# A change to a kernel

A Trainium2 kernel in raw Bass. Each change is traced through the code before it is run; then its result is given, and at the end why.

## The inputs

From the reference program:

~~~python
D_MODEL = 2048
BATCH = 1
SEQ = 256
DEPTH = 1
D_MIX = D_MODEL
D_RNN = D_MIX // 2
RNN_BLOCKS = 16
RNN_BLOCK = D_RNN // RNN_BLOCKS
CONV_WIDTH = 4
LRU_C = 8.0
MLA_HEADS = 8
QK_NOPE = 128
QK_ROPE = 64
V_HEAD = 128
D_ATT = MLA_HEADS * V_HEAD
Q_LORA = 512
KV_LORA = 512
ROPE_THETA = 10000.0
Q_BLOCK = 128
EPS = 1e-6
IN_SPLITS = (D_RNN, D_RNN, Q_LORA, KV_LORA, QK_ROPE, D_ATT)
D_IN = D_RNN + D_RNN + Q_LORA + KV_LORA + QK_ROPE + D_ATT
ADA_SCALE = 0.5
DEPTH_2 = 2
CHUNK = 64
N_A_LAYERS = DEPTH_2 // 2
N_B_LAYERS = DEPTH_2 - N_A_LAYERS
HEAD_DIM = 128
A_HEADS = D_MODEL // (2 * HEAD_DIM)
A_QK_WIDTH = A_HEADS * 2 * HEAD_DIM
A_V_WIDTH = A_HEADS * 2 * HEAD_DIM
B_HEADS = D_MODEL // HEAD_DIM
B_WIDTH = B_HEADS * HEAD_DIM
ROT_DIM = HEAD_DIM // 4
ROPE_THETA_2 = 500000.0
D_FF = 256 * ((8 * D_MODEL // 3 + 255) // 256)
CONV_WIDTH_2 = 3
_drawn_inputs = setup_inputs
def setup_inputs(seed=0):
    out = dict(first_inputs(seed))
    for name, value in second_inputs(seed + 1).items():
        if name != "x":
            out[name + "_2"] = value
    return out
def setup_inputs(seed=0):
    import zlib
    import numpy as np
    out = dict(_drawn_inputs(seed))
    spreads = {}
    factors = {'conv_b': 4.911,
     'b_rg_a': 25.26,
     'b_rg_x': 8.0,
     'q_a_norm': 8.0,
     'kv_a_norm': 8.0,
     'q_norm_nope': 8.0,
     'q_norm_rope': 8.0,
     'k_norm_nope': 8.0,
     'k_norm_rope': 8.0,
     'ffn_norm_g_2': 3.305,
     'a_q_norm_g_2': 3.837,
     'a_k_norm_g_2': 4.109,
     'a_lambda_k2_2': 44.482,
     'a_subln_g_2': 3.412,
     'kv_norm_g_2': 16.426,
     'ffn_conv_b_2': 8.0}
    for name, (base, spread) in spreads.items():
        noise = np.random.default_rng([zlib.crc32(name.encode()), seed]).standard_normal(out[name].shape)
        drawn = base * np.exp(spread * noise) if base else spread * noise
        out[name] = __import__('jax').numpy.asarray(drawn.astype(out[name].dtype))
    for name, factor in factors.items():
        out[name] = (out[name] * factor).astype(out[name].dtype)
    return out
~~~

## The kernel

This version passes the check below. Parts that the changes do not touch are left out, as marked.

~~~python
from contextlib import ExitStack, contextmanager
import numpy as np
import concourse.bass as bass
from concourse import mybir
F32 = mybir.dt.float32
F32R = mybir.dt.float32r
BF16 = mybir.dt.bfloat16
I32 = mybir.dt.int32
ALU = mybir.AluOpType
ACT = mybir.ActivationFunctionType
AX_X = mybir.AxisListType.X
LN_EXP = "natural_log_exp_and_others"
P = 128
TOK = 256
D = 2048
KT = D // P
# ... lines 17 to 43 left out
RING = 4
# ... lines 45 to 103 left out
    block = lambda n: out[:, n * P:(n + 1) * P]
    k, m = np.arange(P)[:, None], np.arange(P)[None, :]
    block(C_IDENT)[:] = k == m
    block(C_ONES64)[:] = k // ROPE == m // ROPE
    half = ROPE // 2
    same = k // ROPE == m // ROPE
    block(C_TURN)[:] = same * ((k % ROPE == m % ROPE - half) * 1.0 - (k % ROPE == m % ROPE + half))
    block(C_TRI)[:] = k >= m
    block(C_CAUSAL)[:] = np.where(k >= m, 0.0, MASKED)
    block(C_CHUNK)[:] = np.where(k // 64 >= m // 64, 0.0, MASKED)
    block(C_CAP)[:] = np.where(k < m, -MASKED, MASKED)
    block(C_STRICT)[:] = k < m
    f = np.arange(0, ROPE, 2, dtype=np.float32) / np.float32(ROPE)
    inv1 = np.float32(1.0) / np.power(np.float32(10000.0), f, dtype=np.float32)
    f = -np.arange(0, ROT, 2, dtype=np.float32) / np.float32(ROT)
    inv2 = np.power(np.float32(500000.0), f, dtype=np.float32)
    out[:, C_COLS * P] = np.tile(inv1, P // len(inv1))
    out[:, C_COLS * P + 1] = np.tile(np.concatenate([-inv2, inv2]), P // ROT)
    return out
class Tally:
    def __init__(self, sem):
        self.sem, self.n, self.turn, self.per = sem, 0, None, 0
    def now(self):
        return self.n if self.turn is None else self.turn * self.per + self.n
    def next(self, k=1):
        self.n += k
        return self.sem, self.now()
    def one(self):
        self.n += 1
        return self.sem, 1
SEMAPHORES = [
    "const_in", "vec_in", "x_in", "pos_in", "rgw_in",
    "hi_ready", "unit_used", "acc_read",
    "sq_ready", "sums_ready", "sums_read", "rs_ready",
    "split_me", "hi_out", "lo_out",
    "scores_ready", "scores_read", "turned_ready", "turned_read", "mixed_ready", "mixed_read",
    "heads_out", "probs_out", "conv_out", "max_ready", "weights_ready", "angle_ready", "table_ready",
    "for_act", "for_dve", "res_ready", "c_in", "cols_ready",
    "squares_summed", "turn_in", "out_squares", "gate_used", "gate_summed", "dve_step", "act_step", "store0", "store1",
    "breaks_ready", "breaks_high", "stream_turned", "stream_rows", "rows_summed", "rows_out"]
class Tallies:
    def __init__(self, sems):
        (self.const_in, self.vec_in, self.x_in, self.pos_in, self.rgw_in,
         self.hi_ready, self.unit_used, self.acc_read,
         self.sq_ready, self.sums_ready, self.sums_read, self.rs_ready,
         self.split_me, self.hi_out, self.lo_out,
         self.scores_ready, self.scores_read, self.turned_ready, self.turned_read,
         self.mixed_ready, self.mixed_read,
         self.heads_out, self.probs_out, self.conv_out, self.max_ready, self.weights_ready, self.angle_ready,
         self.table_ready, self.for_act, self.for_dve, self.res_ready, self.c_in, self.cols_ready,
         self.squares_summed, self.turn_in, self.out_squares, self.gate_used, self.gate_summed,
         self.dve_step, self.act_step, self.store0, self.store1, self.breaks_ready, self.breaks_high,
         self.stream_turned, self.stream_rows, self.rows_summed, self.rows_out, *slots) = [Tally(s) for s in sems]
        self.raw_in, self.unit_split = slots[:RING], slots[RING:]
        self.all = [self.const_in, self.vec_in, self.x_in, self.pos_in, self.rgw_in,
                    self.hi_ready, self.unit_used, self.acc_read,
                    self.sq_ready, self.sums_ready, self.sums_read, self.rs_ready,
                    self.split_me, self.hi_out, self.lo_out,
                    self.scores_ready, self.scores_read, self.turned_ready, self.turned_read,
                    self.mixed_ready, self.mixed_read,
                    self.heads_out, self.probs_out, self.conv_out, self.max_ready, self.weights_ready, self.angle_ready,
                    self.table_ready, self.for_act, self.for_dve, self.res_ready, self.c_in,
                    self.cols_ready, self.squares_summed, self.turn_in, self.out_squares,
                    self.gate_used, self.gate_summed, self.dve_step, self.act_step, self.store0, self.store1, self.breaks_ready, self.breaks_high,
                    self.stream_turned, self.stream_rows, self.rows_summed, self.rows_out, *slots]
    @contextmanager
    def turns(self, eng, count, **per):
        names = SEMAPHORES + [f"{name}{s}" for name in ("raw_in", "unit_split") for s in range(RING)]
        with eng.Fori(0, count) as i:
            start = [t.n for t in self.all]
            for t, name in zip(self.all, names):
                t.turn, t.per = i, per.get(name, 0)
            yield i
            moved = {name: t.n - n for name, t, n in zip(names, self.all, start) if t.n != n}
            assert moved == {k: v for k, v in per.items() if v}, f"a turn moves {moved}"
            for t, n in zip(self.all, start):
                t.n, t.turn = n + t.per * count, None
def splits(units):
    return {f"unit_split{s}": units // RING for s in range(RING)}
FIRST_SEMAPHORES = (
# ... lines 184 to 190 stand in the diff
    def __init__(self, sems):
        (self.zeroed, self.ada_used, self.mod_ready, self.mod_read, self.xm_ready, self.half_out, self.half_added, self.lora_read, self.w1_used,
# ... lines 193 to 199 stand in the diff
def ada_on_tensor(n):
    return n % KT >= ADA_SHARED.get(n // KT, KT)
def ada_taken(n):
    mine = ada_on_tensor(n)
    return sum(1 for m in range(n + 1) if ada_on_tensor(m) == mine)
N_VECTORS = len(VEC_ROWS) - 1 + 2 + 3 + 1
FIRST_PACK = 6
RES_STAGES = 6
UNIT = 64
FIRST_SLOT = 0
WEIGHTS_STEP, TILES_STEP, MOVING_SHIFT = 0, 64, 16
HALF_PAIR = 2 * UK * 256 + 52
WEIGHTS_SHIFT = 4
SLOT_PAIR = -(-2 * HALF_PAIR // 64) * 64
UNITS = 32 + 96 + 32 + 2 * (2 * 88 + 2 * 48) + 96 + 32
def vector_loads(t):
    for name, rows in VEC_ROWS[1:]:
        at = VEC[name]
        if name in ("q_norm_rope", "k_norm_rope"):
            for e in range(2):
                yield at // P, (at % P, 1, e * ROPE), t[name]
            continue
        src = t[name]
        if name == "conv_w":
            src = src.rearrange("l j (f p) -> (l j f) p", p=P)
        elif len(src.shape) == 1:
            src = src.rearrange("(f p) -> f p", p=P)
        else:
            src = src.rearrange("l (f p) -> (l f) p", p=P)
        yield at // P, (at % P, rows, 0), src
    for first, src in ((VEC_CONV_W, t["ffn_conv_w_2"].rearrange("l j (f p) -> (l j f) p", p=P)),
                       (VEC_CONV_B, t["ffn_conv_b_2"].rearrange("l (f p) -> (l f) p", p=P))):
        done, rows = 0, src.shape[0]
        while done < rows:
            n = min(rows - done, P - (first + done) % P)
            yield (first + done) // P, ((first + done) % P, n, 0), src[done:done + n, :]
            done += n
def program(nc, t, out, consts):
    ctx = ExitStack()
    with ctx:
        sems = [ctx.enter_context(nc.semaphore(n)) for n in SEMAPHORES]
        sems += [ctx.enter_context(nc.semaphore(f"{name}{s}")) for name in ("raw_in", "unit_split") for s in range(RING)]
        first_sems = [ctx.enter_context(nc.semaphore(n)) for n in FIRST_SEMAPHORES]
        def flat(tile):
            return tile.rearrange("p a b -> p (a b)")
        def sb(name, shape, dt=F32):
            return ctx.enter_context(nc.sbuf_tensor(name, [P, *shape], dt))
        def begin_at(name, step):
            skip = (step - nc.sbuf_base) % 256
# ... lines 249 to 255 stand in the diff
        wr = sb("wr", [2, SLOT_PAIR], F32R)
        w1_at = wr_at + SLOT_PAIR * 4 - ONE_SPACE * 2
        w1 = nc.alloc_sbuf_tensor_at("w1", [P, ONE_SPACE], F32, offset=w1_at)
        w1_split = nc.alloc_sbuf_tensor_at("w1_split", [P, ONE_SPACE], F32R, offset=w1_at)
        raw = sb("raw", [RING, UK * 256])
        cst = sb("cst", [C_COLS * P + 2])
        ones = sb("ones", [P])
        epsc, tiny = sb("epsc", [1]), sb("tiny", [1])
        identb = sb("identb", [P], BF16)
        causalb = sb("causalb", [P], BF16)
        chunkb = sb("chunkb", [P], BF16)
        vcol = sb("vcol", [PACKS * P])
        mod = sb("mod", [48])
        cosA, sinA = sb("cosA", [TOK]), sb("sinA", [TOK])
        sp8 = sb("sp8", [3, 8])
        small = sb("small", [48])
        S = [sb(f"S{e}", [2, TOK]) for e in range(2)]
        positions = S[0].bitcast(I32)
        LR = nc.alloc_sbuf_tensor_at("LR", [P, 2, 2, 3 * P], F32R, offset=nc.sbuf_base - 4 * TOK * 4)
        sq = [sb(f"sq{e}", [2, TOK]) for e in range(2)]
        rs = sb("rs", [2, TOK])
        tmp = [sb(f"tmp{e}", [2, TOK]) for e in range(2)]
        YS = GROUP * 2 * TOK * 4
        ARENA = 32 * 1024
        begin_at("slab_gap", TILES_STEP)
        SLAB = YS + 2 * MOVING_SHIFT + ARENA
        slab = ctx.enter_context(nc.sbuf_tensor("slab", [P, SLAB], mybir.dt.uint8))
        base = nc.sbuf_base - SLAB
        begin_at("stream_gap", TILES_STEP)
        stream = sb("stream", [KT * 2 * TOK + 2 * MOVING_SHIFT // 4], F32R)
        xs_at = nc.sbuf_base - KT * 2 * TOK * 4 - 2 * MOVING_SHIFT
        def moving_tiles(tensor, tiles):
            return tensor[:, MOVING_SHIFT // 4:MOVING_SHIFT // 4 + tiles * 2 * TOK].rearrange("p (k n) -> p k n", k=tiles)
        xs = moving_tiles(stream, KT)
        xm = nc.alloc_sbuf_tensor_at("xm", [P, KT, TOK], F32, offset=xs_at)
        xm_low = nc.alloc_sbuf_tensor_at("xm_low", [P, KT, TOK], F32R, offset=xs_at)
        half = nc.alloc_sbuf_tensor_at("half", [P, KT, TOK], F32, offset=xs_at + KT * TOK * 4)
        gate_sum = [None, nc.alloc_sbuf_tensor_at("gate_sum1", [P, GATE_COLS], F32, offset=xs_at + KT * TOK * 4)]
        ys = moving_tiles(nc.alloc_sbuf_tensor_at("ys", [P, GROUP * 2 * TOK + 2 * MOVING_SHIFT // 4], F32R, offset=base), GROUP)
        class Overlay:
            def __init__(self, prefix, start):
                self.prefix, self.at = prefix, start
            def __call__(self, name, shape, dt=F32):
                n = 4 if dt != BF16 else 2
                where = self.at
                self.at += -(-n * int(np.prod(shape)) // 32) * 32
                assert self.at <= base + SLAB, (self.prefix, name, self.at - base)
                return nc.alloc_sbuf_tensor_at(self.prefix + name, [P, *shape], dt, offset=where)
        tail = base + 16 * 2 * TOK * 4 + 2 * MOVING_SHIFT
        aring = nc.alloc_sbuf_tensor_at("aring", [P, ADA_RING, 1024], F32, offset=base)
        qx = nc.alloc_sbuf_tensor_at("qx", [P, LT, TOK], F32, offset=base)
        kvx = nc.alloc_sbuf_tensor_at("kvx", [P, LT, TOK], F32, offset=base + LT * TOK * 4)
        xc = nc.alloc_sbuf_tensor_at("xc", [P, 4, 2, TOK], F32, offset=base + 8 * TOK * 4)
        ri = nc.alloc_sbuf_tensor_at("ri", [P, 4, 2, 2 * TOK], F32, offset=base + 16 * TOK * 4)
        o = Overlay("pro_", tail)
        xrow = o("xrow", [2, D])
        ada = o("ada", [2 * D])
        packs = o("packs", [PACKS, P])
        o = Overlay("one_", tail)
        rgw = o("rgw", [2, 8, P])
        gate_sum[0] = nc.alloc_sbuf_tensor_at("gate_sum0", [P, GATE_COLS], F32, offset=o.at)
        p1 = [o(f"p{e}", [3 * P]) for e in range(2)]
        pT1 = [o(f"pT{e}", [3 * P]) for e in range(2)]
        qn, kn = o("qn", [8, TOK]), o("kn", [8, TOK])
        v1 = o("v", [2, HEADS * V_DIM])
        qpe = o("qpe", [4, TOK])
        ssq = sb("ssq", [2, TOK])
        rx, rxT = sb("rx", [TOK]), sb("rxT", [2])
        kpe = sb("kpe", [TOK])
        cos1, sin1 = sb("cos1", [TOK]), sb("sin1", [TOK])
        xrp = sb("xrp", [2, 3 + TOK])
        ones_r = sb("ones_r", [P], F32R)
        tri_r = sb("tri_r", [P], F32R)
        o = Overlay("two_", tail)
        qA, kA, vA = o("q", [2, TOK]), o("k", [2, TOK]), o("v", [2, TOK])
        pA, wA, wTA = o("p", [2, 3 * P]), o("w", [3 * P]), o("wT", [3 * P])
        oA = o("o", [2, TOK])
        qturn, kturn = o("qturn", [2, TOK]), o("kturn", [2, TOK])
        o = Overlay("three_", tail)
        LB = [o(f"L{e}", [3 * P]) for e in range(2)]
# ... lines 336 to 374 left out
        def _(sp):
            T = Tallies(sems)
# ... lines 377 to 401 left out
            def ada_load(part, r):
# ... lines 403 to 405 left out
                if n >= ADA_RING:
                    m = n - ADA_RING
                    sp.wait_ge((F.ada_product if ada_on_tensor(m) else F.ada_used).sem, ada_taken(m))
# ... lines 409 to 473 left out
            for k in range(12, KT):
                lora_load(k)
            for _ in range(RING):
                gate_load()
            for i in range(4):
                quarter_load(i, 3)
                if i:
                    gate_load()
            for n, (what, g) in enumerate(U_PAIRS):
                if what in ("nope", "rope"):
                    w = t["w_uq"][0].rearrange("(k p) (h e) -> p k h e", p=P, e=NOPE + ROPE)
                else:
                    w = t["w_ukv"][0].rearrange("(k p) (h e) -> p k h e", p=P, e=NOPE + V_DIM)
                per, e0, e1 = {"nope": (2, 0, NOPE), "rope": (4, NOPE, NOPE + ROPE), "knope": (2, 0, NOPE),
                             "v": (2, NOPE, NOPE + V_DIM)}[what]
                one_load(*((lambda n, j=j: unit_tiles(n)[:, :, j * (256 // per):(j + 1) * (256 // per)],
                            w[:, :, per * g + j, e0:e1]) for j in range(per)))
                gate_load()
                if n >= 7:
                    gate_load()
                if n == 6:
                    recurrent_load()
            for i in range(4):
                quarter_load(4 + i, 3)
                for _ in range((2, 2, 0, 0)[i]):
                    gate_load()
            for n in range(N_GA):
                pair_load(GA + 256 * (n // 4), n % 4)
            assert gate_loads[0] == GATE_LOADS
            def output_product(w, row=0, blocks=KT):
                per = 2 * -(-blocks // UK)
                with T.turns(sp, 4, **splits(per)) as i:
                    for e in range(2):
                        pair(w, bass.ds(i * 512 + e * 256, 256), blocks, row)
            def woven_product(w):
                for rows in (range(0, KT - UK, UK), range(KT - UK, KT, UK)):
                    for e in range(2):
                        for k in rows:
                            load((whole, tiles(w, k * P, slice(e * 256, e * 256 + 256))))
                with T.turns(sp, 3, **splits(8)) as i:
                    for e in range(2):
                        pair(w, bass.ds(i * 512 + (512 + e * 256), 256))
            w_out = t["w_out"][0]
            for n in range(8):
                cols = slice(n * 256, (n + 1) * 256)
                pair(w_out, cols)
                if n == 0:
                    for u in range(4):
                        tiles_back = slice(u * UK, (u + 1) * UK)
                        sp.wait_ge(F.w1_used.sem, ONE_UNITS - 3 + u)
                        sp.dma_start(h[:, tiles_back, :], h_kept[:, tiles_back, :]).then_inc(F.h_back.sem, 16)
            def ffn(layer):
                up = t["ffn_w_up_2"][layer]
                for g in range(2):
                    with T.turns(sp, GROUP // 2, **splits(2 * UK)) as i:
                        for e in range(2):
                            for k in range(0, KT, UK):
                                load(*((lambda slot, z=z: whole(slot)[:, :, z * P:(z + 1) * P],
                                        tiles(up, k * P, bass.ds(i * 256 + (z * D_FF + (g * GROUP + e) * P), P)))
                                       for z in range(2)))
                    output_product(t["ffn_w_down_2"][layer], g * GROUP * P, GROUP)
            qkv = t["a_w_qkv_2"][0]
            with T.turns(sp, A_HEADS // 2, **splits(24)) as i:
                for e in range(2):
                    for part in range(3):
                        pair(qkv, bass.ds(i * 512 + (part * D + e * 256), 256))
            woven_product(t["a_w_o_2"][0])
            ffn(0)
            for w, at in ((t["b_w_kv_2"], 0), (t["b_w_kv_2"], D), (t["b_w_q_2"][0], 0)):
                with T.turns(sp, B_HEADS // 4, **splits(8)) as i:
                    for e in range(2):
                        pair(w, bass.ds(i * 512 + (at + e * 256), 256))
            woven_product(t["b_w_o_2"][0])
            ffn(1)
            sp.wait_ge(T.rows_out.sem, 1)
            sp.dma_start(out[0, 0:P, 7 * TOK:8 * TOK], ob[1][:, 0, :]).then_inc(T.store1.sem, 16)
        @block.gpsimd
        def _(pool):
            F = FirstBlock(first_sems)
            for k0, kn in ADA_PARTS:
# ... lines 554 to 559 stand in the diff
            F = FirstBlock(first_sems)
            units, pairs = [FIRST_SLOT], [0]
            def next_acc():
                a = acc[pairs[0] % 2]
                if pairs[0] >= 2:
                    pe.wait_ge(*T.acc_read.next())
                else:
                    take(2 * pairs[0], 2 * pairs[0] + 1)
                pairs[0] += 1
                return a
            def unit_product(a, right, k0, blocks, before=None, tokens_out=False):
                s = units[0] % RING
                units[0] += 1
                pe.wait_ge(*T.unit_split[s].next())
                for k in range(k0, min(k0 + UK, blocks)):
                    if before:
                        before(k)
                    both_halves = slot_of(s)[:, :, (k - k0) * 256:(k - k0 + 1) * 256]
                    high, low = both_halves[:, 0, :], both_halves[:, 1, :]
                    x, first, last = right(k), k == 0, k == blocks - 1
                    for j in range(2):
                        cols = slice(j * P, j * P + P)
                        if tokens_out:
                            wide = (a[:, j, :], x[:, cols], both_halves)
                            short = (a[:, j, 0:256], x[:, 256 + j * P:256 + j * P + P], high)
                        else:
                            wide = (a[:, j, :], high[:, cols], x)
                            short = (a[:, j, 0:256], low[:, cols], x[:, 0:TOK])
                        for ops in ((short, wide) if last else (wide, short)):
                            mm = pe.matmul(*ops, start=first and ops is wide, stop=last and ops is wide)
                mm.then_inc(T.unit_used.sem, 1)
            def pair(right, blocks=KT, before=None, after=None, acc_wait=True, tokens_out=False):
                a = next_acc()
                for n, k0 in enumerate(range(0, blocks, UK)):
                    unit_product(a, right, k0, blocks, before, tokens_out)
                    if after:
                        after(n)
            def rows_pair(right, blocks, after):
                a = next_acc()
                for n, k0 in enumerate(range(0, blocks, UK)):
                    s = units[0] % RING
                    units[0] += 1
                    pe.wait_ge(*T.unit_split[s].next())
                    here = range(k0, min(k0 + UK, blocks))
                    final = here[-1] == blocks - 1
                    for k, j in [(k, j) for j in range(2) for k in here] if final else [(k, j) for k in here for j in range(2)]:
                        high, low = [half_of(part, s)[:, (k - k0) * 256:(k - k0 + 1) * 256] for part in range(2)]
                        x_high, x_low = [right(k)[:, part * TOK + j * P:part * TOK + (j + 1) * P] for part in range(2)]
                        out, last = a[:, j, 0:256], k == blocks - 1
                        pe.matmul(out, x_high, high, start=k == 0, stop=False)
                        pe.matmul(out, x_high, low, start=False, stop=False)
                        mm = pe.matmul(out, x_low, high, start=False, stop=last)
                        if last:
                            mm.then_inc(T.rows_summed.sem, 1)
                    if not final:
                        mm.then_inc(T.unit_used.sem, 1)
                    after(n)
            def feature_sums(src, weights, out, first=True, last=True):
                for e in range(2):
                    mm = pe.matmul(out, weights, src[:, e, :], start=first and e == 0, stop=last and e == 1)
                return mm
            pe.wait_ge(*T.const_in.next(16))
            pe.wait_ge(T.c_in.sem, 16)
            pe.transpose(turned[:, 0:KT], packs[0:KT, 0, :], cst[0:KT, 0:KT]).then_inc(F.turned_ready.sem, 1)
            pe.wait_ge(F.zeroed.sem, len(ADA_PARTS))
            for b in range(4):
                pe.matmul(bank(b), ident, ada[:, 2 * D - 512:2 * D], start=True, stop=False)
            pe.wait_ge(*T.x_in.next(16))
            pe.wait_ge(T.dve_step.sem, 1)
            for g in range(KT // 2 + 1):
                if g < KT // 2:
                    out, ready, read = ((turned, F.turned_ready, F.turned_read), (scores, F.scores_ready, F.scores_read))[g % 2]
                    if g != 1:
                        pe.wait_ge(*read.next())
                    for e in range(2):
                        for m in range(2):
                            at = 256 * e + P * m
                            mm = pe.transpose(out[:, at:at + P], xrow[:, m, (2 * g + e) * P:(2 * g + e + 1) * P], ident)
                    mm.then_inc(ready.sem, 1)
                if g:
# ... lines 640 to 672 left out
            def ada_products(part):
                out = (scores, sums)[part]
                for r in range(ADA_SHARED[part], KT):
# ... lines 676 to 681 left out
                    mm.then_inc(F.ada_product.sem, 1)
# ... lines 683 to 701 left out
            def split_unit():
                n = one_units[0]
                one_units[0] += 1
                pe.wait_ge(*F.low_out.next())
                return high_tiles(n), low_tiles(n)
            def three_products(out, high, low, j, k, k0, first, last):
                cols = slice(j * P, (j + 1) * P)
                x_high, x_low = xm_high[:, k0 + k, :], xm_low[:, k0 + k, :]
# ... lines 710 to 1131 left out
        def _(act):
            T = Tallies(sems)
# ... lines 1134 to 1210 left out
            act.dma_start(h_kept, h[:, :, :]).then_inc(F.h_kept.sem, 16)
            act.wait_ge(F.h_kept.sem, 16)
            act.wait_ge(F.xm_ready.sem, KT)
            for u in range(4):
                f(xm_high[:, u * UK:(u + 1) * UK, :], xm[:, u * UK:(u + 1) * UK, :], ACT.Copy).then_inc(F.high_ready.sem, 1)
            high_units = [GR_AT]
            def high(count=1):
                for _ in range(count):
# ... lines 1219 to 1222 left out
                    f(high_tiles(n), unit_tiles(n), ACT.Copy).then_inc(F.high_out.sem, 1)
# ... lines 1224 to 1546 left out
        def _(dve):
            T = Tallies(sems)
# ... lines 1549 to 1562 left out
            def evac(out_tiles, tiles=2, units=4, by=None, split=0):
# ... lines 1564 to 1567 left out
                dve.tensor_reduce(out_tiles, a[:, 0:tiles, :].rearrange("p t (b c) -> p t c b", b=2), axis=AX_X, op=ALU.add)\
# ... lines 1569 to 1613 left out
            def ada_rows(part, r0, r1):
                k0, kn = ADA_PARTS[part]
                here = ada[:, 2 * P * k0:2 * P * (k0 + kn)]
                for r in range(r0, r1):
# ... lines 1618 to 1621 left out
                    stt(here, aring[:, n % ADA_RING, 0:2 * kn * P], small[:, 8 + r:9 + r], here, ALU.mult, ALU.add)\
                        .then_inc(*F.ada_used.one())
            def modulated(part):
# ... lines 1625 to 1633 left out
                tt(*here, ALU.add).then_inc(*F.mod_read.one())
                own(F.mod_read)
                scales = mod[:, KT + k0:KT + k0 + kn]
                step(ts(scales, scales, 1.0, None, ALU.add))
                own()
                for k in range(k0, k0 + kn):
                    ts(xm[:, k, :], xm[:, k, :], mod[:, KT + k:KT + k + 1], mod[:, k:k + 1], ALU.mult, ALU.add)\
# ... lines 1641 to 1657 left out
            def quarter_out(q, i):
                dve.wait_ge(F.w1_used.sem, QUARTER_AT[q] + i + 1)
                here = half[:, 2 * i:2 * i + 2, :]
                tt(here, two((turned, sums)[i % 2]), here, ALU.add).then_inc(F.half_added.sem, 1)
# ... lines 1662 to 1682 left out
            step(ts(turns_of[:, :, :], turns_of[:, :, :], ROUND, ROUND, ALU.add, ALU.subtract))
            for n, part in enumerate(TWO_PI_PARTS):
                ada_rows(2, 4 + n, 5 + n)
                own()
                step(stt(ang[:, :, :], turns_of[:, :, :], -part, ang[:, :, :], ALU.mult, ALU.add))
# ... lines 1688 to 1698 left out
            for c in (cos1, cosA):
                w = ts(c[:, :], c[:, :], -1.0, HALF_PI, ALU.mult, ALU.add)
# ... lines 1701 to 1706 left out
            step(ts(p_, e_, 2.0, None, ALU.add))
# ... lines 1708 to 1721 left out
            for n in range(13, 1, -2):
                step(stt(p_, p_, 1.0 / n, s2, ALU.add, ALU.mult))
                ada_rows(3, 5 + (13 - n) // 2, 6 + (13 - n) // 2)
                own()
            step(stt(p_, p_, 1.0, s_, ALU.add, ALU.mult))
# ... lines 1727 to 1729 left out
            step(stt(p_, p_, 2.0, s2, ALU.mult, ALU.add))
# ... lines 1731 to 1740 left out
            step(ts(small[:, 4:5], small[:, 4:5], -LAMBDA_INIT, None, ALU.add))
# ... lines 1742 to 1756 left out
            def rotate(x, m, turned_x, cos, sin, ready, read):
# ... lines 1758 to 1761 left out
                return tt(x, x, m, ALU.add)
# ... lines 1763 to 1775 left out
            def rnn_in(it):
# ... lines 1777 to 1783 left out
                tt(xrp[:, :, 3:3 + TOK], out.rearrange("p (a b) -> p a b", a=2), half[:, 2 * it:2 * it + 2, :], ALU.add)\
                    .then_inc(*read.one())
                own(read)
            def conv(it):
                for j in range(4):
                    for e in range(2):
                        tap = col("conv_w", j * 8 + 2 * it + e)
                        if j == 0:
                            w = ts(xc[:, it, e, :], xrp[:, e, 0:TOK], tap, col("conv_b", 2 * it + e), ALU.mult, ALU.add)
                        else:
                            w = stt(xc[:, it, e, :], xrp[:, e, j:j + TOK], tap, xc[:, it, e, :], ALU.mult, ALU.add)
# ... lines 1795 to 1813 left out
            def next_row():
# ... lines 1815 to 1822 left out
                else:
                    own(T.gate_used)
                    w = stt(here, raw[:, n % RING, :], c, here, ALU.mult, ALU.add)
                w.then_inc(*T.gate_used.one())
            def xm_lows(u):
                tiles = slice(u * UK, (u + 1) * UK)
                dve.wait_ge(F.high_ready.sem, u + 1)
                tt(xm_low[:, tiles, :], xm[:, tiles, :], xm_high[:, tiles, :], ALU.subtract)
            low_units = [GR_AT]
            def low(count=1):
                for _ in range(count):
                    n = low_units[0]
                    low_units[0] += 1
                    dve.wait_ge(*F.high_out.next())
                    tt(low_tiles(n), unit_tiles(n), high_tiles(n), ALU.subtract).then_inc(F.low_out.sem, 1)
# ... lines 1838 to 1885 left out
            def rnn_squares(it):
# ... lines 1887 to 1891 left out
                stt(one_minus[it][:, :, :], a2[:, :, :], 1.0, one_minus[it][:, :, :], ALU.add, ALU.mult)\
# ... lines 1893 to 1895 left out
            def rnn_scan(it):
# ... lines 1897 to 1901 left out
                for e in range(2):
                    w = dve.tensor_tensor_scan(xc[:, it, e, :], ri[:, it, e, 0:TOK], ri[:, it, e, TOK:2 * TOK], 0.0,
                                               ALU.mult, ALU.add)
# ... lines 1905 to 1911 left out
            def rnn_gate(i):
                dve.wait_ge(F.w1_used.sem, GR_AT + i + 1)
                here = half[:, 8 + 2 * i:10 + 2 * i, :]
                tt(here, two(bank(GR_BANK[i])), here, ALU.add).then_inc(F.bank_read[GR_BANK[i]].sem, 1)
# ... lines 1916 to 1925 left out
                rnn_gate(i)
            for hd in range(8):
                it = hd // 2
                maxima(hd % 2, SM1, F.scores_ready)
                if hd == 0:
                    rnn_gate(3)
                if hd % 2 == 0 and it >= 2:
                    rnn_lo(it - 2)
                    att_lo(it - 2)
                if hd % 2 == 0:
                    if it >= 2:
                        own(T.lo_out)
                    rnn_squares(it)
                else:
                    rnn_scan(it)
                latent_weights(hd)
                low(2 if hd < 7 else 1)
                if hd % 2 and it:
                    rnn_out(it - 1)
                    att_out(it - 1)
            rnn_lo(2)
            att_lo(2)
            own(T.lo_out)
            split_units(1)
            rnn_out(3)
            split_units(1)
            rnn_lo(3)
            dve.wait_ge(T.gate_summed.sem, 2)
            tt(mod[:, 2 * KT:3 * KT], sums[:, 0:KT], vcol[:, VEC["b_ada"] + 2 * KT:VEC["b_ada"] + 3 * KT], ALU.add)\
                .then_inc(F.sums_read.sem, 1)
            att_out(3)
            split_units(1)
            att_lo(3)
            def residual_product(blocks=KT, gain=None, stored=False, gated=False, first_splits=4, woven=False):
                units = -(-blocks // UK)
                def rows_of_last_pair():
                    split_units(units - 3)
                    a = acc[pairs[0] % 2]
                    dve.wait_ge(T.stream_rows.sem, 1)
                    dve.wait_ge(T.store1.sem, 4 * 16)
                    for m in range(2):
                        dve.wait_ge(T.rows_summed.sem, m + 1)
                        tt(ob[1][:, m, :], a[:, m, 0:256], fin[1][:, m, :], ALU.add).then_inc(T.rows_out.sem, 1)
                def two_pairs(first, i=None, final=False):
                    for e in range(2):
                        if final and e == 1:
                            rows_of_last_pair()
                            continue
                        if first and woven:
                            evac(S[e][:, :, :], units=(7, 1)[e], split=2)
                        else:
                            evac(S[e][:, :, :], units=units, split=first_splits if first and e == 0 else units)
                        at = 2 * e if first else i * 4 + (4 + 2 * e)
                        def ds(start, n):
                            return slice(start + at, start + at + n) if first or final else bass.ds(start + at, n)
                        tiles = ds(0, 2)
                        if gated:
                            for j in range(2):
                                w = stt(h[:, ds(j, 1), :], S[e][:, j:j + 1, :], mod[:, ds(2 * KT + j, 1)],
                                        h[:, ds(j, 1), :], ALU.mult, ALU.add)
                        else:
                            w = tt(fin[e][:, :, :] if stored else h[:, tiles, :], h[:, tiles, :], S[e][:, :, :], ALU.add)
                        w.then_inc(*T.res_ready.one())
                        if gain is not None:
                            own(T.res_ready)
                            for j in range(2):
                                w = ts(tmp[e][:, j:j + 1, :], h[:, ds(j, 1), :], vcol[:, ds(gain + j, 1)], None, ALU.mult)
                            w.then_inc(*T.split_me.one())
                            dve.wait_ge(*T.sq_ready.next())
                            if first and e == 0:
                                w = dve.tensor_copy(ssq[:, :, :], sq[e][:, :, :])
                            else:
                                w = tt(ssq[:, :, :], ssq[:, :, :], sq[e][:, :, :], ALU.add)
                            w.then_inc(*T.squares_summed.one())
                            lo(xs[:, tiles, :], tmp[e][:, :, :])
                two_pairs(True)
                per = dict(unit_used=2 * units, hi_ready=2 * units, acc_read=2, res_ready=2)
                if gain is not None:
                    per.update(split_me=2, sq_ready=2, squares_summed=2, hi_out=2, lo_out=2)
                with T.turns(dve, 2 if stored else 3, **per) as i:
                    two_pairs(False, i)
                if stored:
                    two_pairs(False, 2, final=True)
            dve.wait_ge(F.h_back.sem, 4 * 16)
            residual_product(gated=True, gain=VEC["attn_norm_g_2"])
            def head_norm(to, src, gain):
                dve.wait_ge(*T.rs_ready.next())
                stt(to[:, :, :], src[:, :, :], col(gain), rs[:, :, :], ALU.mult, ALU.mult).then_inc(*T.heads_out.one())
                own(T.heads_out)
            def head_turn(x, turned_x):
                here, m = x[0:ROT, :, :], tmp[1][0:ROT, :, :]
                dve.wait_ge(*T.turn_in.next(32))
                tt(m, turned_x[0:ROT, :, :], both(sinA)[0:ROT, :, :], ALU.mult)
                step(tt(here, here, both(cosA)[0:ROT, :, :], ALU.mult))
                own()
                tt(here, here, m, ALU.add).then_inc(*T.heads_out.one())
            def diff_weights():
                dve.wait_ge(*T.scores_read.next(2))
                step(dve.reciprocal(small[:, 36:40], small[:, 28:32]))
                own()
                step(ts(small[:, 38:40], small[:, 38:40], small[:, 4:5], None, ALU.mult))
                for m in range(2):
                    part = slice(m * P, m * P + (m + 1) * P)
                    w = ts(wA[:, part], pA[:, 0, part], small[:, 36 + m:37 + m], None, ALU.mult)
                step(w)
                own()
                for m in range(2):
                    part = slice(m * P, m * P + (m + 1) * P)
                    w = stt(wA[:, part], pA[:, 1, part], small[:, 38 + m:39 + m], wA[:, part], ALU.mult, ALU.add)
                w.then_inc(*T.weights_ready.one())
            def diff_out(turn=None, last=False):
                dve.wait_ge(*T.mixed_ready.next())
                dve.tensor_copy(oA[:, :, :], two(mixed)).then_inc(*T.mixed_read.one())
                own(T.mixed_read)
                dve.tensor_copy(small[:, 47:48], oA[:, 0, 0:1]).then_inc(*T.for_act.one())
                if turn:
                    split_units(1)
                dve.wait_ge(*T.sq_ready.next(3 if turn else 1))
                tt(sq[0][:, 0, :], sq[0][:, 0, :], sq[0][:, 1, :], ALU.add).then_inc(*T.out_squares.one())
                if turn:
                    turn()
                if turn or last:
                    split_units(1)
                dve.wait_ge(*T.rs_ready.next())
                for d in range(2):
                    w = stt(tmp[0][:, d, :], oA[:, d, :], small[:, 40 + d:41 + d], rs[:, 0, :], ALU.mult, ALU.mult)
                w.then_inc(*T.split_me.one())
            def diff_out_lo(tiles):
                own(T.split_me)
                lo(ys[:, tiles, :], tmp[0][:, :, :])
            def two_heads(first, i=None):
                for e in range(2):
                    live = not (first and e == 0)
                    split_units(1)
                    if live:
                        maxima(0, SM2, T.scores_ready)
                        split_units(1)
                        maxima(1, SM2, T.scores_ready)
                    else:
                        split_units(1)
                        roots_in()
                    split_units(2)
                    evac(S[0][:, :, :], by="rows")
                    if live:
                        diff_weights()
                    split_units(1)
                    head_norm(qA, S[0], "a_q_norm_g_2")
                    if not live:
                        tokens_roots()
                    split_units(3)
                    evac(S[1][:, :, :], by="rows")
                    split_units(1)
                    head_turn(qA, qturn)
                    head_norm(kA, S[1], "a_k_norm_g_2")
                    split_units(1)
                    if live:
                        diff_out(lambda: head_turn(kA, kturn))
                    else:
                        T.sq_ready.n += 2
                        head_turn(kA, kturn)
                        split_units(2)
                    evac(vA[:, :, :], by="partitions")
                    if live:
                        diff_out_lo(slice(0, 2) if first else bass.ds(i * 4 + (2 + 2 * e), 2))
            two_heads(True)
            with T.turns(dve, A_HEADS // 2 - 1, unit_used=24, hi_ready=24, acc_read=6, scores_ready=4, max_ready=4, scores_read=4,
                         weights_ready=2, rs_ready=6, heads_out=8, mixed_ready=2, mixed_read=2, for_act=2, split_me=2,
# ... lines 2093 to 2103 left out
            def ffn(layer):
# ... lines 2105 to 2108 left out
                def pair_of_tiles(g, ds, e):
                    evac(UG[e][:, :, 2:2 + TOK], by="rows")
                    taps = [vcol[:, ds(VEC_CONV_W + (layer * 3 + j) * FT + g * GROUP)] for j in range(3)]
                    step(ts(cv[e][:, :], UG[e][:, 1, 0:TOK], taps[0], vcol[:, ds(VEC_CONV_B + layer * FT + g * GROUP)],
                            ALU.mult, ALU.add))
                    own()
                    step(stt(cv[e][:, :], UG[e][:, 1, 1:1 + TOK], taps[1], cv[e][:, :], ALU.mult, ALU.add))
                    own()
                    stt(cv[e][:, :], UG[e][:, 1, 2:2 + TOK], taps[2], cv[e][:, :], ALU.mult, ALU.add)\
# ... lines 2118 to 2161 left out
            def stick_breaks(e, bank_read):
                z, l, a = banks[e], LB[e], AB[e]
                dve.wait_ge(*T.for_dve.next())
                step(stt(l[:, :], z[:, 0:3 * P], 0.0, l[:, :], ALU.max, ALU.add))
# ... lines 2166 to 2254 left out
~~~

## The check

Each version is built for the chip and then run in the instruction-level simulator with its race detector on. The run must end, and the outputs must be finite and agree with the reference within bounds. A version can fail by a data race, a semaphore race, a deadlock, NaN or inf, wrong values, a read of memory that it has not written, or a refusal by the build. The simulator fills memory that was never written with NaN and refuses most reads of bytes that still belong to an earlier tile. The race detector takes semaphore waits and drains, with what follows from them, as order. Queue order serves between TensorE's matmuls and transposes, except in the row-tile case below; on another engine it does not order a compute instruction's write after an earlier compute instruction's read, whatever the distance. It also counts as data races, when nothing orders them, two engines on one PSUM bank and 32-partition quadrant, reads included; two matmuls from different row tiles of one tiling mode into one bank and quadrant; and two Pool instructions in which different Q7 cores both read or both write the same 16 partitions, the cores being counted from each operand's start partition. A wait on an engine's compute instruction covers its earlier compute instructions. Most reads of SBUF or PSUM bytes last written under another tensor's name are refused, padding included.

## Change 1, to the kernel above

~~~diff
--- before.py
+++ after.py
@@ -184,7 +184,7 @@
     ["zeroed", "ada_used", "mod_ready", "mod_read", "xm_ready", "half_out", "half_added", "lora_read", "w1_used",
      "one_turned_ready", "one_turned_read", "one_sums_ready", "one_sums_read", "one_sq_ready", "one_rs_ready",
      "one_scores_ready", "one_scores_read", "one_mixed_ready", "one_mixed_read", "one_heads_out", "rgw_zeroed", "pack_in",
-     "ada_product", "high_ready", "high_out", "low_out", "h_kept", "h_back"]
+     "ada_product", "high_ready", "high_out", "low_out", "h_kept", "h_back", "swd", "swe"]
     + [f"ada_in{s}" for s in range(ADA_RING)] + [f"w1_in{s}" for s in range(ONE_RING)]
     + [f"bank_read{b}" for b in range(4)] + [f"gate_in{s}" for s in range(RING)])
 class FirstBlock:
@@ -193,7 +193,7 @@
          self.turned_ready, self.turned_read, self.sums_ready, self.sums_read, self.sq_ready, self.rs_ready,
          self.scores_ready, self.scores_read, self.mixed_ready, self.mixed_read, self.heads_out, self.rgw_zeroed,
          self.pack_in, self.ada_product, self.high_ready, self.high_out, self.low_out,
-         self.h_kept, self.h_back, *slots) = [Tally(s) for s in sems]
+         self.h_kept, self.h_back, self.swd, self.swe, *slots) = [Tally(s) for s in sems]
         self.ada_in, slots = slots[:ADA_RING], slots[ADA_RING:]
         self.w1_in, slots = slots[:ONE_RING], slots[ONE_RING:]
         self.bank_read, self.gate_in = slots[:4], slots[4:]
@@ -249,7 +249,8 @@
             if skip:
                 sb(name, [skip // 4])
         h = sb("h", [KT, TOK])
-        xm_high = nc.alloc_sbuf_tensor_at("xm_high", [P, KT, TOK], F32R, offset=nc.sbuf_base - KT * TOK * 4)
+        ta, tb = sb("ta", [16]), sb("tb", [16])
+        xm_high = nc.alloc_sbuf_tensor_at("xm_high", [P, KT, TOK], F32R, offset=nc.sbuf_base - 32 * 4 - KT * TOK * 4)
         h_kept = nc.dram_tensor("h_kept", (P, KT, TOK), F32, kind="Internal").ap()
         begin_at("weights_gap", WEIGHTS_STEP)
         wr_at = nc.sbuf_base
@@ -554,6 +555,11 @@
                 pool.memset(ada[:, 2 * P * k0:2 * P * (k0 + kn)], 0.0).then_inc(F.zeroed.sem, 1)
             pool.wait_ge(F.turned_ready.sem, 1 + KT // 4 + 1)
             pool.memset(rgw[:, :, :, :], 0.0).then_inc(F.rgw_zeroed.sem, 1)
+            pool.memset(ta[:, :], 1.0).then_inc(F.swe.sem, 1)
+            pool.memset(tb[:, :], 1.0).then_inc(F.swe.sem, 1)
+            pool.wait_ge(F.swe.sem, 2)
+            pool.dma_start(ta[:, :], tb[:, :], accum_op=ALU.add).then_inc(F.swd.sem, 16)
+            pool.wait_ge(F.swd.sem, 16)
         @block.tensor
         def _(pe):
             T = Tallies(sems)
~~~

### Trace

1. The hunks, in order.
 - `FIRST_SEMAPHORES` gains "swd" and "swe" after "h_back".
 - `FirstBlock.__init__` unpacks `self.swd, self.swe` before `*slots`.
 - SBUF gains `ta` and `tb`, each [P, 16] F32, after `h`. The `xm_high` offset subtracts 32 * 4 more.
 - The Pool block gains two memsets, a wait on swe, an accumulating DMA `ta += tb` on swd, and a wait on swd.

2. Do the semaphore names still match their slots? The list order is h_kept, h_back, swd, swe, then `ada_in`. The unpack order is `self.h_kept, self.h_back, self.swd, self.swe, *slots`. The slot slices start at `slots[:ADA_RING]` as before, so `ada_in[0]` stays the first slot. There are 48 names in `SEMAPHORES` and 8 ring ones. The first block has 30 names plus small rings, far from the 256 that the Trainium skill (architecture overview) gives. This closes.

3. Does `xm_high` still lie exactly on `h`? Call the start of `h` B. `h` takes 16*256*4 = 16384 bytes. `ta` takes 16*4 = 64 and `tb` 64, both whole multiples of 32, so padding adds nothing. After them `nc.sbuf_base` is B + 16512. The new offset is B + 16512 - 128 - 16384 = B, and the tensor ends at B + 16384, where `ta` begins. So `act`'s write of `xm_high` does not reach `ta` or `tb`, and `h_kept` still saves what that write covers.

4. What moves behind them? `begin_at("weights_gap", WEIGHTS_STEP)` pads to 0 modulo 256. If B is 0 modulo 256, the old skip was 0 and the new skip is (0 - 128) % 256 = 128, giving a gap tensor of 32 floats. `wr_at` moves by 256 and everything after it by the same amount, so the later gaps are unchanged modulo 256. Other residues of B move it by 0 or 256. `w1_at`, `LR`, `xs_at` and `base` are formed from the moved bases, so their relations hold.

5. Could `w1` now reach down over `tb`? Its offset is `wr_at + SLOT_PAIR * 4 - ONE_SPACE * 2` and its size ONE_SPACE * 4, so it is centred on `wr`. `ONE_SPACE` is left out. `w1` reaches below `wr` only if ONE_SPACE exceeds 8448, and it would then have met `h` in the passing version. Nothing reads `ta` or `tb` outside the new block, but their bytes would be shared. The printed lines do not show such an overlap.

6. Is there room? With UK = 4, `wr` is 2*4224*4 = 33792, `raw` 16384, `stream` 32800, and `slab` 77856 if GROUP is 22. `C_COLS`, `PACKS` and lines 336 to 374 are left out, so the total cannot be formed. The visible part comes near 211 KB against about 208 KiB (212992). Growth is at most 256 bytes. This is a residual risk that no printed line turns into an overflow.

7. Are the memsets legal and ordered? `pool.memset(ta[:, :], 1.0)` and that of `tb` write separate SBUF bytes, all starting at partition 0, so each Q7 core keeps its own 16 partitions. Each increments swe by 1. `pool.wait_ge(F.swe.sem, 2)` needs both, and swe has no other increment, so no different set of increments can meet it. Core-to-core drift on Pool is covered by that semaphore wait.

8. Is the DMA legal? Per-element accumulate is tied to SWDGE by the Trainium skill (DMA page), and it is issued from `pool`. Both sides are SBUF F32 [128, 16], so there is no cast. Each destination element is named once. The skill warns that an accumulating DMA loses other writes to its destination while in flight. Here the only earlier write of `ta` is the memset, finished at swe = 2, and nothing writes it afterwards. Both operands were written under their own names, so the read-modify-write meets 1.0 and 1.0 and gives 2.0, finite.

9. Can the waits hang? swd starts at 0, the DMA adds 16, and the wait asks for 16. It is a dedicated semaphore. Memset of `rgw` already issued its `F.rgw_zeroed` increment before the new lines, so no consumer waits on the added work, and the printed Pool block ends there.

10. Does the result touch an output? No printed line reads `ta`, so values stay those of the passing kernel.

11. Weighing: the riskiest access is the accumulating read and write of `ta`, closed by `pool.wait_ge(F.swe.sem, 2)` before it and `pool.wait_ge(F.swd.sem, 16)` after it. The remaining doubt is up to 256 bytes of SBUF, which would be a refusal by the build. The forecast is a pass.

Verdict before the run: it passes the check (chance of passing: 85 in 100).

### Result

The version passed the check.

## Why change 1 passed

A near version failed with a semaphore race:

~~~text
SemaphoreRace: SP (I-583) increments semaphore 183:h_back from 2 to 18 and is not ordered after Pool (I-1934)'s wait for it >= 2, which can be met by Pool (I-1931) (incremented it to 1), Pool (I-1932) (incremented it to 2) and also by this update: on hardware the wait may pass after either.
~~~

From that version to this one:

~~~diff
--- before.py
+++ after.py
@@ -185,5 +185,5 @@
      "one_turned_ready", "one_turned_read", "one_sums_ready", "one_sums_read", "one_sq_ready", "one_rs_ready",
      "one_scores_ready", "one_scores_read", "one_mixed_ready", "one_mixed_read", "one_heads_out", "rgw_zeroed", "pack_in",
-     "ada_product", "high_ready", "high_out", "low_out", "h_kept", "h_back", "swd"]
+     "ada_product", "high_ready", "high_out", "low_out", "h_kept", "h_back", "swd", "swe"]
     + [f"ada_in{s}" for s in range(ADA_RING)] + [f"w1_in{s}" for s in range(ONE_RING)]
     + [f"bank_read{b}" for b in range(4)] + [f"gate_in{s}" for s in range(RING)])
@@ -194,5 +194,5 @@
          self.scores_ready, self.scores_read, self.mixed_ready, self.mixed_read, self.heads_out, self.rgw_zeroed,
          self.pack_in, self.ada_product, self.high_ready, self.high_out, self.low_out,
-         self.h_kept, self.h_back, self.swd, *slots) = [Tally(s) for s in sems]
+         self.h_kept, self.h_back, self.swd, self.swe, *slots) = [Tally(s) for s in sems]
         self.ada_in, slots = slots[:ADA_RING], slots[ADA_RING:]
         self.w1_in, slots = slots[:ONE_RING], slots[ONE_RING:]
@@ -556,7 +556,7 @@
             pool.wait_ge(F.turned_ready.sem, 1 + KT // 4 + 1)
             pool.memset(rgw[:, :, :, :], 0.0).then_inc(F.rgw_zeroed.sem, 1)
-            pool.memset(ta[:, :], 1.0).then_inc(F.h_back.sem, 1)
-            pool.memset(tb[:, :], 1.0).then_inc(F.h_back.sem, 1)
-            pool.wait_ge(F.h_back.sem, 2)
+            pool.memset(ta[:, :], 1.0).then_inc(F.swe.sem, 1)
+            pool.memset(tb[:, :], 1.0).then_inc(F.swe.sem, 1)
+            pool.wait_ge(F.swe.sem, 2)
             pool.dma_start(ta[:, :], tb[:, :], accum_op=ALU.add).then_inc(F.swd.sem, 16)
             pool.wait_ge(F.swd.sem, 16)
@@ -2013,5 +2013,5 @@
                 if stored:
                     two_pairs(False, 2, final=True)
-            dve.wait_ge(F.h_back.sem, 2 + 4 * 16)
+            dve.wait_ge(F.h_back.sem, 4 * 16)
             residual_product(gated=True, gain=VEC["attn_norm_g_2"])
             def head_norm(to, src, gain):
~~~

The easiest place to break was the wait between the two Pool memsets and the accumulating DMA. It needs a semaphore that no unordered update can also bring to the awaited value. Here both carry `.then_inc(F.swe.sem, 1)`, nothing else printed touches `swe`, and `pool.wait_ge(F.swe.sem, 2)` can be met only by both.

The near version put those increments on `h_back`. SP also adds 16 to that semaphore with each of its four `h_kept` reloads, and nothing orders those DMAs after Pool's wait or after the two memsets' increments that it counts. The message names the SP update (I-583, from 2 to 18) against Pool's wait for >= 2 (I-1934), which I-1931 and I-1932 were meant to satisfy. The vector engine's wait had to become `2 + 4 * 16`; with `swe` it is `4 * 16` again. The deciding rule is the message's: a wait must not be satisfiable by a different, unordered increment.

The DMA itself is sound. The Trainium skill (DMA page) allows per-element accumulate only from GpSimd and wants earlier accesses of the same bytes finished. The swe wait finishes both memsets, `swd` is waited for its full 16, and `ta` is not used again. The corrected `xm_high` offset, with `- 32 * 4`, keeps it exactly on `h`, clear of `ta` and `tb`.

On a chip. No chip run of this version is shown, and a pass in the simulator leaves that open.

The trace in hindsight. The forecast was right. Step 7 decided it: swe "has no other increment".

Step 5 is false in "it would then have met `h`": a `w1` reaching slightly below `wr` may meet only `weights_gap`, whose size depends on an unprinted base.

Step 6 is false in "The visible part comes near 211 KB": the printed sizes, with GROUP 22 and without `cst`, `vcol` and the gaps, add up to 204832 bytes; more needs the left-out `C_COLS` and `PACKS`.

Step 10's "No printed line reads `ta`" is false as worded: the accumulating DMA reads `ta`, as step 11 says. Nothing outside the new lines does, so its conclusion stands.

Step 2's counts of 48, 8 and 30 hold, but the ring sizes are left out, so "far from the 256" is a guess; the message already numbers `h_back` 183. The build settles the doubts about space and semaphore count. Steps 5 and 6 rested on left-out lines.

To carry over. When a change adds a wait to a kernel, list every increment of that semaphore on all engines, DMAs included. Give the wait its own semaphore if an unordered one could also meet it.
